# A change to a kernel

A Trainium2 kernel in raw Bass. Each change is traced through the code before it is run; then its result is given, and at the end why.

## The inputs

From the reference program:

~~~python
D_MODEL = 1024
BATCH = 1
SEQ = 256
DEPTH = 1
HEAD_DIM = 64
SWA_HEADS = 8
SWA_KV_HEADS = 2
SWA_WINDOW = 128
SWA_BLOCK = 128
RNN_WIDTH = D_MODEL
RNN_BLOCKS = 16
RNN_BLOCK_WIDTH = RNN_WIDTH // RNN_BLOCKS
RNN_CONV = 4
RGLRU_C = 8.0
MOBA_HEADS = 8
MOBA_BLOCK = 256
MOBA_TOPK = 3
NUM_BUCKETS = 32
MAX_DISTANCE = 2048
D_FF = 2816
FFN_CONV = 3
RMS_EPS = 1e-6
NEG_INF = -1e30
N_BRANCH = 3
SWA_Q = SWA_HEADS * HEAD_DIM
SWA_KV = SWA_KV_HEADS * HEAD_DIM
MOBA_W = MOBA_HEADS * HEAD_DIM
IN_WIDTHS = (SWA_Q, SWA_KV, SWA_KV, RNN_WIDTH, RNN_WIDTH, MOBA_W, MOBA_W, MOBA_W, N_BRANCH * D_MODEL)
IN_OFFSETS = tuple(sum(IN_WIDTHS[:i + 1]) for i in range(len(IN_WIDTHS) - 1))
D_IN = sum(IN_WIDTHS)
D_MIX = SWA_Q + RNN_WIDTH + MOBA_W
DEPTH_2 = 2
CHUNK = 64
MEM_LEN = 256
HEAD_GROUP = 64
A_WIDTH = 384
B_WIDTH = 320
C_WIDTH = 320
MIX_WIDTH = A_WIDTH + B_WIDTH + C_WIDTH
N_MIX_GROUPS = MIX_WIDTH // HEAD_GROUP
C_GROUPS = C_WIDTH // HEAD_GROUP
A_KERNEL = 31
X_HEADS = 4
def setup_inputs(seed=0):
    out = dict(first_inputs(seed))
    for name, value in second_inputs(seed + 1).items():
        if name != "x":
            out[name + "_2"] = value
    return out
def setup_inputs(seed=0):
    import zlib
    import numpy as np
    out = dict(_drawn_inputs(seed))
    spreads = {}
    factors = {'norm_mix': 2.819,
     'qnorm_a': 4.773,
     'knorm_a': 8.0,
     'sinks': 5.302,
     'rnn_conv_b': 4.051,
     'rnn_gate_a_b': 8.0,
     'rnn_gate_x_b': 8.0,
     'qnorm_c': 6.119,
     'knorm_c': 8.0,
     'ffn_conv_b': 4.348,
     'ln_a_g_2': 3.002,
     'ln_a_b_2': 3.082,
     'ln_c_g_2': 3.085,
     'ln_c_b_2': 4.079,
     'norm_x_g_2': 7.356,
     'norm_mem_g_2': 4.947,
     'norm_final_g_2': 8.449,
     'norm_ffn_g_2': 3.677}
    for name, (base, spread) in spreads.items():
        noise = np.random.default_rng([zlib.crc32(name.encode()), seed]).standard_normal(out[name].shape)
        drawn = base * np.exp(spread * noise) if base else spread * noise
        out[name] = __import__('jax').numpy.asarray(drawn.astype(out[name].dtype))
    for name, factor in factors.items():
        out[name] = (out[name] * factor).astype(out[name].dtype)
    return out
~~~

## The kernel

This version passes the check below. Parts that the changes do not touch are left out, as marked.

~~~python
from contextlib import ExitStack
import numpy as np
import concourse.bass as bass
from concourse import mybir
ALU = mybir.AluOpType
ACT = mybir.ActivationFunctionType
F32 = mybir.dt.float32
F32R = mybir.dt.float32r
U32 = mybir.dt.uint32
I32 = mybir.dt.int32
AX_X = mybir.AxisListType.X
P = 128
T = 256
TB = T // P
# ... lines 15 to 17 left out
NHEAD = 16
# ... lines 19 to 31 left out
BAND = 384
# ... lines 33 to 59 left out
N_VEC0_DMAS = sum(VROW[name] < P for name, _ in VEC)
# ... lines 61 to 70 left out
def plan(w):
# ... lines 72 to 74 left out
    def dense(stage, src, cols, reader, kchunks=DC, k0=0):
        slots = []
        for c0 in range(0, kchunks, 8):
            n = min(8, kchunks - c0)
            parts, at = [], 0
            for col, width in cols:
# ... lines 81 to 86 left out
    def modulator(n=1):
        for _ in range(n):
# ... lines 89 to 103 left out
    dense("va", w_in, [(VA, 128)], "act")
    for j in range(2):
        dense("vc", w_in, [(VC + j * 256, 256)], "act")
# ... lines 107 to 148 left out
                groups.append(("up2", [(slot, 8)], "dve"))
            for j in range(4):
                dense("down2", w["ffn_w_down_2"][0], [(j * 256, 256)], "dve", FC)
    return groups
def build_program(nc, w, onehot, out, bias_dram):
    groups = plan(w)
    first_slot, at = [], 0
    for _, slots, _ in groups:
        first_slot.append(at)
        at += len(slots)
    n_dense = at
    stage_groups = {}
    for g, (stage, _, _) in enumerate(groups):
        stage_groups.setdefault(stage, []).append(g)
    order, pair_seq, reads_at = [], {}, {}
    count = {"act": 0, "dve": 0}
    for g, (_, _, reader) in enumerate(groups):
        if reader:
            count[reader] += 1
            reads_at[g] = count[reader]
            pair_seq[g] = len(order)
            order.append(g)
    landed_at, total, size_of, plain_no, split_no, slot_of = {}, [0] * RAW, {}, {}, {}, []
    def raw_of(n):
        return RING + n if n < RAW - RING else (n - (RAW - RING)) % RING
    n = 0
    for stage, slots, reader in groups:
        for parts, _ in slots:
            if reader is None:
                plain_no[n] = len(plain_no)
            else:
                split_no[n] = len(split_no)
                slot_of.append(n)
            total[raw_of(n)] += 16 * len(parts)
            landed_at[n] = total[raw_of(n)]
            size_of[n] = 256 * max(p[1] + p[2] for p in parts)
            n += 1
    n_split = len(split_no)
    bands = nc.dram_tensor("bias_bands", (NHEAD, P, BAND), F32).ap()
    mod_slots = [first_slot[g] for g in stage_groups["mod"]]
    mod_on_pe = (0, 2, 5, 7)
    pe_no = {j: i for i, j in enumerate(mod_on_pe)}
    dve_mods = [j for j in range(24) if j not in mod_on_pe]
    dve_no = {j: i for i, j in enumerate(dve_mods)}
    column_no = {j: i for i, j in enumerate([1, 3, 4, 0, 2, 5, 6, 7, *range(8, 24)])}
    def moe_raw(k):
        return RING + k % RAW if k % RAW < RAW - RING else raw_of(n_dense + k % RAW - (RAW - RING))
    ctx = ExitStack()
    with ctx:
        def sb(name, shape, dt=F32):
            return ctx.enter_context(nc.sbuf_tensor(name, shape, dt))
        sems = {}
        def sem(name):
            if name not in sems:
                sems[name] = ctx.enter_context(nc.semaphore(name))
            return sems[name]
        raw = sb("raw", [P, RAW, SLOT])
        whi = sb("whi", [P, SPLIT, SLOT], F32R)
        wlo = sb("wlo", [P, SPLIT, SLOT], F32R)
        xT = sb("xT", [P, DC, T])
        hh = sb("hh", [P, DC, T], F32R)
        hl = sb("hl", [P, DC, T], F32R)
        with nc.sbuf_tensor("opf", [P, 2, 24 * T], F32) as opf:
            pass
        oph = sb("oph", [P, 24, T], F32R)
        opl = sb("opl", [P, 24, T], F32R)
        work = sb("work", [P, DC, T])
        arena = sb("arena", [P, 5888])
        vec = sb("vec", [P, N_VEC])
        mod = sb("mod", [P, 48])
        gain = sb("gain", [P, DC])
        coef = sb("coef", [P, DC])
        tiny = sb("tiny", [P, 8, DC])
        cact = sb("cact", [P, DC])
        rt = sb("rt", [P, T])
        ident = sb("ident", [P, P])
        ones = sb("ones", [P, P])
# ... lines 226 to 231 left out
        misc = ctx.enter_context(nc.psum_tensor("misc", [P, 4, 512], F32))
# ... lines 233 to 254 left out
        relb = arena[0:32, 2400:2400 + NHEAD]
        brow = arena[0:NHEAD, 2560:2560 + 512]
        x_tok = work[:, :, :].rearrange("p a b -> p (a b)").rearrange("p (i d) -> p i d", i=TB)
        qa, ka, qc, kc = aview(0, 4, T), aview(1024, 2, T), aview(1536, 4, T), aview(2560, 4, T)
        va, vc = aview(3584, TB, 128), aview(3840, TB, 512)
# ... lines 260 to 263 left out
        pt_buf = [work[:, 4:6, :].rearrange("p a b -> p (a b)")[:, 0:384],
                  aview(4864, 384)]
        bias_buf = [work[:, 6, :], work[:, 7, :]]
# ... lines 267 to 317 left out
        def att_bank(i):
            return misc[:, 3, 0:T]
# ... lines 320 to 326 left out
        def _(sp):
# ... lines 328 to 331 left out
            for _, slots, _ in groups:
                for parts, _ in slots:
# ... lines 334 to 380 left out
        def _(pool):
# ... lines 382 to 392 left out
            def vector_loads():
# ... lines 394 to 411 left out
                    flat = w[name]
                    dims = "abc"[:len(flat.shape) - 1]
                    if len(flat.shape) == 1:
                        flat = flat.rearrange("(r p) -> r p", p=P)
                    elif len(flat.shape) == 2:
                        flat = flat.rearrange("a (r p) -> (a r) p", p=P)
                    else:
                        flat = flat.rearrange("a b (r p) -> (a b r) p", p=P)
                    done = 0
                    while done < rows:
                        q = r + done
                        k = min(rows - done, P - q % P)
                        pool.dma_start(stage_rows[q % P:q % P + k, q // P, :], flat[done:done + k, :])\
                            .then_inc(sem("vec_landed" if q >= P else "vec0_landed"), 16)
                        done += k
                pool.dma_start(oh, onehot).then_inc(sem("table_landed"), 16)
                pool.dma_start(relb, w["rel_bias"]).then_inc(sem("table_landed"), 16)
                pool.dma_start(sinks[:], bass.AP(w["sinks"].tensor, 0, [[0, P], [1, 8]])).then_inc(sem("table_landed"), 16)
            vector_loads()
            link(pool.memset(hsel[:], 0.0))
            link(pool.memset(hsel[0:64, 0:162:32], 1.0))
            link(pool.memset(hsel[64:128, 1:162:32], 1.0))
            link(pool.memset(spread[:], 1.0))
            for b in range(4):
                rows = spread[32 * b:32 * b + 32, :]
                link(pool.affine_select(out=rows, in_=rows, compare_op=ALU.is_ge, fill=0.0, base=512 * b,
                                        pattern=[[1, 512]], channel_multiplier=-64))
                link(pool.affine_select(out=rows, in_=rows, compare_op=ALU.is_ge, fill=0.0, base=63 - 512 * b,
                                        pattern=[[-1, 512]], channel_multiplier=64))
            pool.memset(consts[:, 2:3], 0.0).then_inc(sem("tables_ready"), 1)
            pool.wait_ge(sem("mod_direct"), 1)
            pool.wait_ge(sem("mod_summed"), 1)
            pool.memset(xrp[:, :, 0:3], 0.0).then_inc(sem("xr_padded"), 1)
            for k, name in enumerate(("rnn_gate_a_w", "rnn_gate_x_w")):
                for half in range(2):
                    src = w[name][0].rearrange("(t h) c d -> h c t d", h=2)
                    pool.dma_start(gw[64 * half:64 * half + 64, k], src[half]).then_inc(sem("gate_w_landed"), 16)
            pool.wait_ge(sem("brow_ready"), 2)
            pool.dma_start(bands, brow[:, 0:BAND].unsqueeze(1).to_broadcast([NHEAD, P, BAND])).then_inc(sem("bands_stored"), 16)
            pool.wait_ge(sem("bands_stored"), 16)
            pool.wait_ge(sem("rnn_ob_lo"), 2)
            for h in range(NHEAD):
                if h >= 2:
                    pool.wait_ge(sem("att_max"), 2 * (h - 1))
                pool.dma_start(bias_buf[h % 2], bass.AP(bands.tensor, h * P * BAND + P - 1, [[BAND - 1, P], [1, T]]))\
                    .then_inc(sem(f"bias_landed{h % 2}"), 16)
            for l in range(2):
                pool.wait_ge(sem("dve_read"), reads_at[stage_groups[("down", "down2")[l]][-1]])
                link(pool.memset(yap[:, :, 0:30], 0.0))
                pool.memset(prod[:, :, 0:2], 0.0).then_inc(sem("mix_padded"), 1)
                pool.wait_ge(sem("h_lo"), DC * (NORM[f"mix{l}"] + 1))
                pool.dma_start(m_tok, w["mem_2"][0].rearrange("(i p) d -> p i d", p=P)).then_inc(sem("mem_landed"), 16)
                pool.wait_ge(sem("mem_turned"), 4 * (l + 1))
                pool.dma_start(wsl, w["gmlp_ws_2"][l].rearrange("g i j -> i g j")).then_inc(sem("ws_landed"), 16)
                pool.wait_ge(sem("ws_landed"), 16 * (l + 1))
                pool.wait_ge(sem("mix_padded"), l + 1)
                pool.memset(wsl[0:64, :, 64:128], 0.0).then_inc(sem("ws_masked"), 1)
                pool.wait_ge(sem("mix_v_normed"), 3 * (l + 1))
                for k in range(3):
                    for half in range(2):
                        g = 2 * k - 1 + half
                        if g < 0:
                            continue
                        pool.dma_start(gb[64 * half:64 * half + 64, k, :],
                                       bass.AP(w["gmlp_b_2"].tensor, (l * 5 + g) * P, [[0, 64], [1, P]]))\
                            .then_inc(sem("gb_landed"), 16)
            pool.dma_start(rw[:], w["moe_router_2"][0].rearrange("(c p) e -> p c e", p=P)).then_inc(sem("router_landed"), 16)
            pool.wait_ge(sem("h_scaled"), DC * (NORM["ffn1"] + 1))
            pool.wait_ge(sem("ws_masked"), 2)
            pool.memset(tri, 1.0).then_inc(sem("moe_consts"), 1)
            pool.wait_ge(sem("moe_consts"), 1)
            pool.affine_select(out=tri, in_=tri, compare_op=ALU.is_gt, fill=0.0, base=0, pattern=[[1, P]],
                               channel_multiplier=-1).then_inc(sem("moe_consts"), 1)
            pool.wait_ge(sem("moe_consts"), 2)
            pool.iota(iota, pattern=[[1, P]], base=0, channel_multiplier=0,
                      allow_small_or_imprecise_dtypes=True).then_inc(sem("moe_consts"), 1)
        @block.scalar
        def _(act):
            st = {"hi": 0}
            def ahead(i):
                while st["hi"] <= min(i, n_split - 1):
                    i_, n = st["hi"], slot_of[st["hi"]]
                    st["hi"] += 1
# ... lines 495 to 506 left out
            def norm(name, src, after, shift=None):
                k = NORM[name]
                for j in range(4):
                    g = stage_groups[after][j]
                    ahead(split_no[first_slot[g]] + len(groups[g][1]) + 1)
                    act.wait_ge(sem("dve_read"), reads_at[g])
# ... lines 513 to 563 left out
            for j, g in enumerate(stage_groups["xr"]):
                ps = split_group(g)
                act.copy(xrp[:, 2 * j:2 * j + 2, 3:3 + T], ps).then_inc(sem("act_read"), 1)
            for j, g in enumerate(stage_groups["yr"]):
                ps = split_group(g)
                act.copy(yg[:, 2 * j:2 * j + 2, :], ps).then_inc(sem("act_read"), 1)
# ... lines 570 to 575 left out
            def decay_tanh():
# ... lines 577 to 580 left out
                act.wait_ge(sem("act_read"), reads_at[stage_groups["yr"][-1]])
# ... lines 582 to 594 left out
            act.wait_ge(sem("bands_stored"), 16)
            i = 0
            for stage, dst in tiles:
                for j, g in enumerate(stage_groups[stage]):
# ... lines 599 to 606 left out
                    act.copy(dst[:, 2 * j:2 * j + 2, :], ps).then_inc(sem("act_read"), 1)
                    if i in (3, 4):
                        inner(i - 3)
                    if i in (5, 6):
                        hidden_out(i - 5)
                    i += 1
            for j, g in enumerate(stage_groups["va"]):
                ps = split_group(g)
                act.copy(va, ps[:, :, 0:P]).then_inc(sem("act_read"), 1)
            act.wait_ge(sem("qk_ss"), 7)
            act.activation(rt[:], misc[:, 0, 0:T], ACT.Sqrt, bias=consts[:, 0:1], scale=1.0 / HD)\
                .then_inc(sem("root_ready"), 1)
            def values_out(j):
                ps = split_group(stage_groups["vc"][j])
                act.copy(vc[:, :, j * 256:(j + 1) * 256], ps).then_inc(sem("act_read"), 1)
            def expo(h):
                b, s = h % 2, small[:, h % 2]
                act.wait_ge(sem("att_negmax"), h + 1)
                act.activation(s_buf[b][:, 0:P], s_buf[b][:, 0:P], ACT.Exp, bias=s[:, 2:3], accum_out=s[:, 4:5])\
                    .then_inc(sem("att_exp"), 1)
                act.activation(s_buf[b][:, P:384], s_buf[b][:, P:384], ACT.Exp, bias=s[:, 3:4], accum_out=s[:, 5:6])\
                    .then_inc(sem("att_exp"), 1)
                if h < 8:
                    act.activation(s[:, 6:8], s[:, 2:4], ACT.Exp, bias=sinks[:, h:h + 1]).then_inc(sem("att_exp"), 1)
            def turned(h):
                act.wait_ge(sem("att_pt"), h + 1)
                if h >= 2:
                    act.wait_ge(sem("att_o"), h - 1)
                act.copy(pt_buf[h % 2], misc[:, 2, 0:384]).then_inc(sem("att_pt_sb"), 1)
            def out_high(i):
                act.wait_ge(sem("att_o"), 2 * i + 2)
                chunk = i if i < 4 else 8 + i
                act.copy(oph[:, chunk], att_bank(i)).then_inc(sem("att_out_hi"), 1)
            def gate(i):
                ps = split_group(stage_groups["g"][i])
                act.activation(g_tanh(*divmod(i, 3)), ps, ACT.Tanh, scale=0.5).then_inc(sem("act_read"), 1)
            values_out(0)
            act.wait_ge(sem("rnn_ob_lo"), 2)
            expo(0)
            for h in range(NHEAD):
                if h + 1 < NHEAD:
                    expo(h + 1)
                if h == 0:
                    values_out(1)
                turned(h)
                if h % 2 == 0 and h >= 2:
                    out_high(h // 2 - 1)
                ahead_of(beside[h], 2 if h < 12 else 3)
                if 1 <= h <= 12:
                    gate(h - 1)
            out_high(7)
            for j in range(4):
                ahead_of(stage_groups["branch_c"][j])
                act.wait_ge(sem("merged_f"), j + 1)
                act.activation(oph[:, 16 + 2 * j:18 + 2 * j, :], mrg[:, j % 2], ACT.Copy, scale=0.5).then_inc(sem("merged_hi"), 1)
            norm("ffn", xT, "w_out", shift=24)
            ups = stage_groups["up"]
            fw, fb = VROW["ffn_conv_w"], VROW["ffn_conv_b"]
            for j in range(FC + 2):
                if j < FC:
                    ps = group(ups[j])
                    if j >= 3:
                        act.wait_ge(sem("u_ready"), j - 2)
                    for m in range(2):
                        act.activation(acc[:, j % 3, m], ps[:, m], ACT.Identity,
                                       scale=vec[:, fw + 88 + 22 * m + j:fw + 89 + 22 * m + j],
                                       bias=vec[:, fb + 22 * m + j:fb + 22 * m + j + 1]).then_inc(sem("up_tap2"), 1)
                if 1 <= j <= FC:
                    act.wait_ge(sem("dve_read"), reads_at[ups[j - 1]])
                    act.activation(sg[:, (j - 1) % 3], acc[:, (j - 1) % 3, 0], ACT.Silu).then_inc(sem("up_silu"), 1)
                if j >= 2:
                    act.wait_ge(sem("u_ready"), j - 1)
                    act.copy(oph[:, j - 2], uf[:, (j - 2) % 3]).then_inc(sem("u_hi"), 1)
            for l in range(2):
                norm(f"mix{l}", xT, ("down", "down2")[l])
                for t, g in enumerate(stage_groups[f"mixa{l}"]):
                    ps = group(g)
                    if t == 2:
                        act.wait_ge(sem("dve_read"), reads_at[stage_groups[f"mixa{l}"][0]])
                    act.activation(sgm[:, t % 2], ps[:, 1], ACT.Sigmoid).then_inc(sem("ya_sig"), 1)
                act.wait_ge(sem("mem_landed"), 16 * (l + 1))
                for i in range(TB):
                    act.activation(m_sq[:, i], m_tok[:, i], ACT.Square, accum_out=tiny[:, 0, i:i + 1]).then_inc(sem("mem_sq"), 1)
                act.wait_ge(sem("mem_sq"), 2 * (l + 1))
                act.activation(tiny[:, 1, 0:2], tiny[:, 0, 0:2], ACT.Sqrt, bias=consts[:, 0:1], scale=1.0 / D)\
                    .then_inc(sem("mem_rt"), 1)
                ps = group(stage_groups[f"mix_bg{l}"][0])
                act.copy(y8[:, 3:5, :], ps).then_inc(sem("act_read"), 1)
                ps = group(stage_groups[f"mix_bgcg{l}"][0])
                act.copy(y8[0:64, 5, :], ps[0:64, 0]).then_inc(sem("mix_bg2"), 1)
                act.copy(cg[:, 2, :], ps[:, 1]).then_inc(sem("act_read"), 1)
                ps = group(stage_groups[f"mix_cg{l}"][0])
                act.copy(cg[:, 0:2, :], ps).then_inc(sem("act_read"), 1)
# ... lines 700 to 709 left out
                act.activation(y8[:, 6:8, :], ps, ACT.Gelu_apprx_tanh).then_inc(sem("act_read"), 1)
                ps = group(stage_groups[f"mix_v{l}"][0])
                act.activation(vb[:, 0:2], ps, ACT.Gelu_apprx_tanh).then_inc(sem("act_read"), 1)
# ... lines 713 to 781 left out
                if l == 0:
                    ups2 = stage_groups["up2"]
                    for j in range(FC + 1):
                        if j < FC:
                            ps = group(ups2[j])
                            if j >= 3:
                                act.wait_ge(sem("dve_read"), reads_at[ups2[j - 3]])
                            act.activation(sg[:, j % 3], ps[:, 0], ACT.Silu).then_inc(sem("up2_silu"), 1)
                        if j >= 1:
                            act.wait_ge(sem("dve_read"), reads_at[ups2[j - 1]])
# ... lines 792 to 858 left out
        def _(pe):
# ... lines 860 to 864 left out
            def free_pair(g):
                q = pair_seq[g]
                if q >= PAIRS:
                    before = order[q - PAIRS]
                    pe.wait_ge(sem(f"{groups[before][2]}_read"), reads_at[before])
            def dense_group(g, xh, xl, weights_move=False, width=256, chunk0=0, each_chunk=None, columns=None):
# ... lines 871 to 874 left out
                for k, (_, nch) in enumerate(slots):
# ... lines 876 to 881 left out
                    for m, c in halves:
# ... lines 883 to 887 left out
                        if weights_move:
                            tok = slice(m * P, (m + 1) * P)
                            ins = three(pair[:, q, m, 0:width], wh[:, 0:width], wl[:, 0:width], xh[:, x, tok],
                                        xl[:, x, tok], start, stop, True)
                        else:
                            col = slice(m * P, (m + 1) * P)
# ... lines 894 to 963 left out
            pe.matmul(misc[0:NHEAD, 3, 0:T], relb, oh, start=True, stop=True).then_inc(sem("pe_start"), 1)
            def gates(t):
# ... lines 966 to 968 left out
                for k in range(2):
                    for half in range(2):
                        p = slice(64 * half, 64 * half + 64)
# ... lines 972 to 977 left out
                dense_group(g, hh, hl)
                if j >= 1:
                    gates(2 * j - 2)
                    gates(2 * j - 1)
            qk_groups = stage_groups["qa"] + stage_groups["ka"] + stage_groups["qc"] + stage_groups["kc"]
            pe.wait_ge(sem("tables_ready"), 1)
            def qk_squares(i):
                pe.wait_ge(sem("qk_sq"), i + 1)
                for m in range(2):
                    t = 2 * i + m
                    ins = pe.matmul(misc[:, 0, 0:T], hsel[:, 32 - 2 * t:160 - 2 * t], qk_sq[:, i % 2, m],
                                    start=(t == 0), stop=(t == 13))
                ins.then_inc(sem("qk_ss"), 1)
            for i, g in enumerate(qk_groups):
                dense_group(g, hh, hl)
                if i == 0:
                    gates(DC - 2)
                    gates(DC - 1)
                if i >= 1:
                    qk_squares(i - 1)
            dense_group(stage_groups["va"][0], hh, hl, weights_move=True, width=P)
            qk_squares(6)
            def spread_roots(tiles):
                for t in tiles:
                    if t % 2 == 0 and t >= 8:
                        pe.wait_ge(sem("qk_normed"), t - 2)
                    rows = slice(32 * (t // 4), 32 * (t // 4) + 32)
                    ins = pe.matmul(spread_bank(t), spread[rows, (t % 4) * P:(t % 4 + 1) * P], rt[rows, :], start=True, stop=True)
                    if t % 2:
                        ins.then_inc(sem("qk_spread"), 1)
            dense_group(stage_groups["vc"][0], hh, hl, weights_move=True)
            def operands(h):
                half = slice(64 * (h % 2), 64 * (h % 2) + 64)
                if h < 8:
                    return qa[half, h // 2], ka[half, h // 4], va[:, :, 64 * (h // 4):64 * (h // 4) + 64]
                h -= 8
                return qc[half, h // 2], kc[half, h // 2], vc[:, :, 64 * h:64 * h + 64]
            def scores(h):
                q, k, _ = operands(h)
                if h >= 2:
                    pe.wait_ge(sem("att_max"), 2 * (h - 1))
                pe.wait_ge(sem("qk_normed"), 6 if h < 8 else 14)
                for i, (qb, kb) in enumerate(((0, 0), (1, 0), (1, 1))):
                    ins = pe.matmul(misc[:, h % 2, i * P:(i + 1) * P], q[:, qb * P:(qb + 1) * P], k[:, kb * P:(kb + 1) * P],
                                    start=True, stop=True)
                ins.then_inc(sem("att_scores"), 1)
            pe.wait_ge(sem("qk_rs"), 1)
            pe.wait_ge(sem("tables_ready"), 1)
            spread_roots(range(6))
            scores(0)
            scores(1)
            spread_roots(range(6, 10))
            dense_group(stage_groups["vc"][1], hh, hl, weights_move=True)
            spread_roots(range(10, 14))
            pe.wait_ge(sem("qk_normed"), 14)
            for h in range(NHEAD):
                pe.wait_ge(sem("att_p"), 2 * (h + 1))
                if h >= 1:
                    pe.wait_ge(sem("att_pt_sb"), h)
                for i in range(3):
                    ins = pe.transpose(misc[:, 2, i * P:(i + 1) * P], s_buf[h % 2][:, i * P:(i + 1) * P], ident[:])
                ins.then_inc(sem("att_pt"), 1)
                if h + 2 < NHEAD:
                    scores(h + 2)
                if h < 12:
                    dense_group(beside[h], hh, hl)
                else:
                    pe.wait_ge(sem("rnn_ob_lo"), 2)
                    dense_group(beside[h], oph, opl, chunk0=4)
                    pe.wait_ge(sem("att_out_lo"), 4)
                    dense_group(stage_groups["branch_a"][h - 12], oph, opl)
                pe.wait_ge(sem("att_pt_sb"), h + 1)
                if 1 <= h <= 12:
                    mod_columns(7 + h)
                i = h // 2
                if h % 2 == 0 and i >= 1:
                    pe.wait_ge(sem("att_out_lo"), i)
                if h in (0, 8):
                    pe.wait_ge(sem("act_read"), reads_at[stage_groups["va"][0] if h == 0 else stage_groups["vc"][1]])
                _, _, v = operands(h)
                half = slice(64 * (h % 2), 64 * (h % 2) + 64)
                o = att_bank(i)
                pe.matmul(o[half], v[:, 0], pt_buf[h % 2][:, 0:T], start=True, stop=False)
                pe.matmul(o[half, P:T], v[:, 1], pt_buf[h % 2][:, T:384], start=False, stop=True).then_inc(sem("att_o"), 1)
            pe.wait_ge(sem("att_out_lo"), 8)
            for g in stage_groups["branch_c"]:
                dense_group(g, oph, opl, chunk0=12)
            into_norm("w_out", "ffn", oph, opl, chunk0=16, each_chunk=lambda x: (sem("merged_lo"), (x - 16) // 2 + 1))
            for i, g in enumerate(stage_groups["up"]):
                dense_group(g, hh, hl, each_chunk=h_chunk(1) if i == 0 else None)
            into_norm("down", "mix0", oph, opl, each_chunk=lambda c: (sem("u_lo"), c + 1),
                      columns={0: {1: 20, 2: 21}, 1: {0: 22, 1: 23}})
            for l in range(2):
                k0 = NORM[f"mix{l}"]
                first = True
                for stage in ("mixa", "mix_bg", "mix_bgcg", "mix_cg", "mix_bin", "mix_binuv", "mix_u", "mix_v"):
                    for g in stage_groups[f"{stage}{l}"]:
                        dense_group(g, hh, hl, each_chunk=h_chunk(k0) if first else None)
                        first = False
                    if stage == "mix_bgcg":
                        pe.wait_ge(sem("mem_scaled"), 2 * (l + 1))
                        for c in range(DC):
                            for i in range(TB):
                                ins = pe.transpose(misc[:, c // 2, (c % 2) * T + i * P:(c % 2) * T + (i + 1) * P],
                                                   m_tok[:, i, c * P:(c + 1) * P], ident[:])
                            if c % 2:
                                ins.then_inc(sem("mem_turned"), 1)
                def keys(j):
                    dense_group(stage_groups[f"xk{l}"][j], oph, opl)
                def values(j):
                    dense_group(stage_groups[f"xv{l}"][j], oph, opl, weights_move=True)
                pe.wait_ge(sem("mem_lo"), DC * (l + 1))
                pe.wait_ge(sem("act_read"), reads_at[stage_groups[f"mix_v{l}"][0]])
                def over_v(src, bank, name):
                    pe.matmul(misc[:, bank, 0:T], ones[64:128, :], src[64:128, 0], start=True, stop=False)
                    pe.matmul(misc[:, bank, 0:T], ones[:], src[:, 1], start=False, stop=False)
                    pe.matmul(misc[:, bank, 0:T], ones[:], src[:, 2], start=False, stop=True).then_inc(sem(name), 1)
                over_v(vb, 0, "means_summed")
                keys(0)
                pe.wait_ge(sem("mix_sq"), 3 * l + 1)
                over_v(sq3, 1, "squares_summed")
                keys(1)
                pe.wait_ge(sem("mix_v_normed"), 3 * (l + 1))
# ... lines 1101 to 1136 left out
                for c in range(DC):
                    rows = slice(32 * (c // 4), 32 * (c // 4) + 32)
# ... lines 1139 to 1156 left out
                pe.wait_ge(sem("dve_read"), reads_at[stage_groups[f"xq{l}"][-1]])
# ... lines 1158 to 1223 left out
            def moe_expert(e, u, p):
                E, Q = e + NE * p, e + (NE + 1) * p
                def gate_or_up(j, kind):
                    for half in range(2):
# ... lines 1228 to 1230 left out
                        for c in range(4):
                            x = slice((4 * half + c) * P, (4 * half + c + 1) * P)
                            col = slice(c * 512, (c + 1) * 512)
# ... lines 1234 to 1244 left out
                def down(j):
# ... lines 1246 to 1248 left out
                    for half in range(2):
# ... lines 1250 to 1252 left out
                        for c in range(2):
                            x = slice((2 * half + c) * P, (2 * half + c + 1) * P)
                            for m in range(2):
                                col = slice(c * D + m * 512, c * D + (m + 1) * 512)
# ... lines 1257 to 1311 left out
        def _(dve):
# ... lines 1313 to 1357 left out
            def mod_slot(j):
                n = mod_slots[j]
                dve.wait_ge(sem(f"landed{raw_of(n)}"), landed_at[n])
                i = dve_no[j]
                if i >= 2:
                    dve.wait_ge(sem("mod_columns"), column_no[dve_mods[i - 2]] + 1)
                for c in range(DC):
                    row = raw[:, raw_of(n), c * 256:(c + 1) * 256]
                    if c == 0:
                        ins = dve.tensor_scalar(macc[:, i % 2], row, cact[:, 0:1], None, ALU.mult)
                    else:
                        ins = dve.scalar_tensor_tensor(macc[:, i % 2], row, cact[:, c:c + 1], macc[:, i % 2], ALU.mult, ALU.add)
                    if c < DC - 1:
                        link(ins)
                    else:
                        ins.then_inc(sem("mod_summed"), 1)
# ... lines 1374 to 1380 left out
            link(dve.memset(brow, NEG))
            dve.wait_ge(sem("c_ready"), 1)
            mod_slot(1)
            mod_slot(3)
            mod_slot(4)
# ... lines 1386 to 1389 left out
            mod_slot(6)
# ... lines 1391 to 1411 left out
            link(dve.tensor_copy(brow[:, 0:T], misc[0:NHEAD, 3, 0:T]))
            dve.memset(brow[0:8, 0:WIN], NEG).then_inc(sem("brow_ready"), 2)
# ... lines 1414 to 1433 left out
            for t in range(DC):
                x = xrp[:, t]
                if t % 2 == 0:
                    ahead_of(stage_groups["yr"][t // 2])
                    dve.wait_ge(sem("act_read"), reads_at[stage_groups["xr"][t // 2]])
# ... lines 1439 to 1459 left out
            def rnn_scan(half):
                q, wm = slice(4 * half, 4 * half + 4), wmul[half]
# ... lines 1462 to 1471 left out
            def rnn_low(half):
                q = slice(4 * half, 4 * half + 4)
# ... lines 1474 to 1483 left out
            ahead_of(stage_groups["va"][0])
            rnn_low(1)
            ahead_of(stage_groups["vc"][0], 0)
# ... lines 1487 to 1489 left out
            dve.wait_ge(sem("act_read"), reads_at[stage_groups["kc"][-1]])
# ... lines 1491 to 1495 left out
            def peak(h):
                b, s = h % 2, small[:, h % 2]
                dve.wait_ge(sem("att_scores"), h + 1)
                dve.wait_ge(sem(f"bias_landed{h % 2}"), 16 * (h // 2 + 1))
                if h >= 2:
                    dve.wait_ge(sem("att_pt"), h - 1)
                floor = sinks[:, h:h + 1] if h < 8 else NEG
                dve.tensor_tensor_reduce(s_buf[b][:, 0:P], misc[:, b, 0:P], bias_buf[b][:, P:T], 1.0, floor, ALU.add, ALU.max,
                                         s[:, 0:1]).then_inc(sem("att_max"), 1)
                dve.tensor_tensor_reduce(s_buf[b][:, P:384], misc[:, b, P:384], bias_buf[b], 1.0, floor, ALU.add, ALU.max,
                                         s[:, 1:2]).then_inc(sem("att_max"), 1)
                dve.wait_ge(sem("att_max"), 2 * h + 2)
                dve.tensor_scalar(s[:, 2:4], s[:, 0:2], -1.0, None, ALU.mult).then_inc(sem("att_negmax"), 1)
            def normalised(h):
                b, s = h % 2, small[:, h % 2]
                dve.wait_ge(sem("att_exp"), 3 * (h + 1) if h < 8 else 24 + 2 * (h - 7))
                if h < 8:
                    link(dve.tensor_tensor(s[:, 4:6], s[:, 4:6], s[:, 6:8], ALU.add))
                link(dve.reciprocal(s[:, 6:8], s[:, 4:6]))
                dve.tensor_scalar(s_buf[b][:, 0:P], s_buf[b][:, 0:P], s[:, 6:7], None, ALU.mult).then_inc(sem("att_p"), 1)
                dve.tensor_scalar(s_buf[b][:, P:384], s_buf[b][:, P:384], s[:, 7:8], None, ALU.mult).then_inc(sem("att_p"), 1)
            def out_low(i):
                chunk = i if i < 4 else 8 + i
                dve.wait_ge(sem("att_out_hi"), i + 1)
                low(opl[:, chunk], att_bank(i), oph[:, chunk], "att_out_lo")
            def gated_branch(j, k):
                g = stage_groups[("branch_a", "branch_b", "branch_c")[k]][j]
                dve.wait_ge(sem("slot_used"), split_no[first_slot[g]] + 1)
                dve.wait_ge(sem("act_read"), reads_at[stage_groups["g"][3 * j + k]])
                dst = mrg[:, j % 2] if k == 2 else g_tanh(j, k)
                dve.scalar_tensor_tensor(dst, g_tanh(j, k), 1.0, pair[:, pair_seq[g] % PAIRS, :, 0:T], ALU.add, ALU.mult)\
                    .then_inc(sem("dve_read"), 1)
            def branches(j):
                gated_branch(j, 1)
                gated_branch(j, 0)
                dve.wait_ge(sem("dve_read"), reads_at[stage_groups["branch_a"][j]])
                link(dve.tensor_tensor(g_tanh(j, 0), g_tanh(j, 0), g_tanh(j, 1), ALU.add))
            dve.wait_ge(sem("table_landed"), 48)
            qk_norm(range(6))
            peak(0)
            peak(1)
            ahead_of(stage_groups["vc"][1], 0)
            qk_norm(range(6, 10))
            normalised(0)
            ahead_of(beside[0], 0)
            qk_norm(range(10, 14))
            for h in range(NHEAD):
                if h >= 1:
                    if h + 1 < NHEAD:
                        peak(h + 1)
                    normalised(h)
                if h >= 13:
                    branches(h - 13)
                ahead_of(beside[h], 1 if h < 12 else 2)
                if h % 2 == 0 and h >= 2:
                    out_low(h // 2 - 1)
                if h < 12:
                    mod_slot(8 + h)
            branches(3)
            out_low(7)
            modulation(8, 20)
            for j, g in enumerate(stage_groups["branch_c"]):
                ahead_of(g, 1)
                if j >= 2:
                    dve.wait_ge(sem("merged_hi"), j - 1)
                    dve.wait_ge(sem("merged_lo"), j - 1)
                gated_branch(j, 2)
                dve.wait_ge(sem("dve_read"), reads_at[g])
                dve.tensor_tensor(mrg[:, j % 2], mrg[:, j % 2], g_tanh(j, 0), ALU.add).then_inc(sem("merged_f"), 1)
                dve.wait_ge(sem("merged_hi"), j + 1)
                dve.scalar_tensor_tensor(opl[:, 16 + 2 * j:18 + 2 * j, :], mrg[:, j % 2], 0.5,
                                         oph[:, 16 + 2 * j:18 + 2 * j, :].bitcast(F32), ALU.mult, ALU.subtract).then_inc(sem("merged_lo"), 1)
            for j, g in enumerate(stage_groups["w_out"]):
                add_modulated(g, j, 16)
            nf = VROW["norm_ffn"]
            link(dve.scalar_tensor_tensor(gain[:], mod[:, 32:40], 1.0, vec[:, nf:nf + DC], ALU.add, ALU.mult))
            norm("ffn", xT, lambda c: gain[:, c:c + 1], shift=24)
            ups = stage_groups["up"]
            for j in range(FC + 2):
                if j < FC:
                    ps = group(ups[j])
                    dve.wait_ge(sem("up_tap2"), 2 * (j + 1))
                    for k, back in ((1, 1), (0, 2)):
                        for m in range(2):
                            a = acc[:, j % 3, m]
                            last = k == 0 and m == 1
                            ins = dve.scalar_tensor_tensor(a[:, back:], ps[:, m, 0:T - back],
                                                           col("ffn_conv_w", 44 * k + 22 * m + j), a[:, back:], ALU.mult, ALU.add)
                            if last:
                                ins.then_inc(sem("dve_read"), 1)
                            elif m == 1:
                                link(ins)
                    dve.wait_ge(sem("dve_read"), reads_at[ups[j]])
                if 1 <= j <= FC:
                    i = j - 1
                    dve.wait_ge(sem("up_silu"), i + 1)
# ... lines 1592 to 1599 left out
            mod_slot(20)
            mod_slot(21)
            ahead(down + 3)
            mod_slot(22)
            ahead(down + 4)
            mod_slot(23)
# ... lines 1606 to 1611 left out
            for l in range(2):
# ... lines 1613 to 1618 left out
                dve.wait_ge(sem("dve_read"), reads_at[g])
# ... lines 1620 to 1647 left out
                dve.wait_ge(sem("act_read"), reads_at[stage_groups[f"mix_cg{l}"][0]])
# ... lines 1649 to 1684 left out
                dve.wait_ge(sem("dve_read"), reads_at[stage_groups[f"mix_binuv{l}"][0]])
                dve.wait_ge(sem("mix_bg2"), l + 1)
                for t in range(3):
                    p = slice(0, 128) if t < 2 else slice(0, 64)
# ... lines 1689 to 1694 left out
                for t in range(3):
                    p = slice(0, 128) if t else slice(64, 128)
                    ps = misc[p, 2 + t // 2, (t % 2) * T:(t % 2 + 1) * T].rearrange("p (i s) -> p i s", i=TB)
                    tmp = vb[p, t].rearrange("p (i s) -> p i s", i=TB)
                    link(dve.tensor_tensor(tmp, ps, gb[p, t, :].unsqueeze(1).to_broadcast([p.stop - p.start, TB, P]), ALU.add))
# ... lines 1700 to 1809 left out
            def placed(dst, e, weighted, name):
                for i in range(TB):
                    if weighted:
                        ins = dve.tensor_scalar(dst[:, i], iota, rankm[:, i, bass.ds(e, 1)], comb[:, i, bass.ds(e, 1)],
                                                ALU.is_equal, ALU.mult)
                    else:
                        ins = dve.tensor_scalar(dst[:, i], iota, rankm[:, i, bass.ds(e, 1)], None, ALU.is_equal)
# ... lines 1817 to 1888 left out
def lay_out(nc, inputs):
    arrays, w = {}, {}
    for name in _INS:
        a = np.ascontiguousarray(inputs[name])
        arrays[f"in_{name}_dram"] = a
        w[name] = nc.dram_tensor(f"in_{name}_dram", a.shape, mybir.dt.from_np(a.dtype), kind="ExternalInput").ap()
    arrays["bucket_onehot_dram"] = bucket_onehot()
    onehot = nc.dram_tensor("bucket_onehot_dram", (32, T), F32, kind="ExternalInput").ap()
    out = nc.dram_tensor("out_0_dram", (1, T, D), F32, kind="ExternalOutput").ap()
    bias_dram = nc.dram_tensor("bias_rows", (NHEAD, 512), F32).ap()
# ... lines 1899 to 1907 left out
~~~

## The check

Each version is built for the chip and then run in the instruction-level simulator with its race detector on. The run must end, and the outputs must be finite and agree with the reference within bounds. A version can fail by a data race, a semaphore race, a deadlock, NaN or inf, wrong values, a read of memory that it has not written, or a refusal by the build. The simulator fills memory that was never written with NaN and refuses most reads of bytes that still belong to an earlier tile.

## Change 1, to the kernel above

~~~diff
--- before.py
+++ after.py
@@ -184,7 +184,7 @@
             size_of[n] = 256 * max(p[1] + p[2] for p in parts)
             n += 1
     n_split = len(split_no)
-    bands = nc.dram_tensor("bias_bands", (NHEAD, P, BAND), F32).ap()
+    bands = nc.dram_tensor("bias_bands", (NHEAD, BAND), F32).ap()
     mod_slots = [first_slot[g] for g in stage_groups["mod"]]
     mod_on_pe = (0, 2, 5, 7)
     pe_no = {j: i for i, j in enumerate(mod_on_pe)}
@@ -447,13 +447,13 @@
                     src = w[name][0].rearrange("(t h) c d -> h c t d", h=2)
                     pool.dma_start(gw[64 * half:64 * half + 64, k], src[half]).then_inc(sem("gate_w_landed"), 16)
             pool.wait_ge(sem("brow_ready"), 2)
-            pool.dma_start(bands, brow[:, 0:BAND].unsqueeze(1).to_broadcast([NHEAD, P, BAND])).then_inc(sem("bands_stored"), 16)
+            pool.dma_start(bands, brow[:, 0:BAND]).then_inc(sem("bands_stored"), 16)
             pool.wait_ge(sem("bands_stored"), 16)
             pool.wait_ge(sem("rnn_ob_lo"), 2)
             for h in range(NHEAD):
                 if h >= 2:
                     pool.wait_ge(sem("att_max"), 2 * (h - 1))
-                pool.dma_start(bias_buf[h % 2], bass.AP(bands.tensor, h * P * BAND + P - 1, [[BAND - 1, P], [1, T]]))\
+                pool.dma_start(bias_buf[h % 2], bass.AP(bands.tensor, h * BAND + P - 1, [[-1, P], [1, T]]))\
                     .then_inc(sem(f"bias_landed{h % 2}"), 16)
             for l in range(2):
                 pool.wait_ge(sem("dve_read"), reads_at[stage_groups[("down", "down2")[l]][-1]])
~~~

### Trace

1. Hunks, in order.
 - Hunk 1: the DRAM tensor `bands` shrinks from `(NHEAD, P, BAND)` to `(NHEAD, BAND)`, so 16 x 384 fp32.
 - Hunk 2, store: the broadcast over P goes. The source is `brow[:, 0:BAND]`, [16, 384] in `arena`. The increment on `bands_stored` stays 16.
 - Hunk 2, load: the offset goes from `h * P * BAND + P - 1` to `h * BAND + P - 1`, and the partition step from `BAND - 1` to `-1`. The destination `bias_buf[h % 2]` and the semaphore `bias_landed{h % 2}` are unchanged.

2. Store shapes. `brow = arena[0:NHEAD, 2560:2560 + 512]`, so `brow[:, 0:BAND]` is 16 partitions of 384 contiguous fp32. The destination is [16, 384], the same shape and dtype. There is no cast, and a plain copy on the gpsimd queue is legal. Each of the 16 rows is 1536 bytes in one run. Shapes agree.

3. Who writes the stored bytes? `link(dve.memset(brow, NEG))` covers all 512 columns. Then `brow[:, 0:T]` is copied from PSUM, and `dve.memset(brow[0:8, 0:WIN], NEG)` increments `brow_ready` by 2. The pool queue waits for `brow_ready` >= 2. Columns 256 to 383 hold NEG from the first memset. Every stored column is written before it is read, and every element of the new `bands` is written by the store.

4. Are the load values the same? Formerly, partition p and column t read address h*128*384 + 127 + 383p + t. That is row p of head h at column 127 - p + t, and each row p was a copy of `brow[h]`. Now the address is h*384 + 127 - p + t, the same column of the only copy.
 - h=0, p=0: columns 127 to 382.
 - h=0, p=1: columns 126 to 381.
 - h=0, p=127: columns 0 to 255.
 - h=7, p=64: 2688 + 63 = 2751 up to 3006, inside head 7's 2688 to 3071.
 - h=15, p=127 starts at 5760; p=0 ends at 5760 + 382 = 6142, below 6144.
 No row leaves its head, and every value equals the old one.

5. Store before load. Could a load overtake the store, since both are on the gpsimd queue? The Trainium skill's DMA page says that DMAs on one queue are not ordered and that the full increment shows the data has landed. `pool.wait_ge(sem("bands_stored"), 16)` lies between them. One DMA still makes the only increment, so 16 means complete. That closes it for DRAM.

6. Reuse of `brow`. The other printed waiter is `act.wait_ge(sem("bands_stored"), 16)`, ahead of the copies into the qa, ka and later tiles that share `arena`. `qc` covers columns 1536 to 2559, and `kc` 2560 to 3583 overlaps `brow`. The smaller store completes sooner, but the wait is still on the completed read of `brow`. No order rested on the store being slow.

7. Double buffer. For h >= 2 the pool waits for `att_max` >= 2*(h-1).
 - h=2 waits for 2: both peaks of head 0 have finished with `bias_buf[0]`.
 - h=9 waits for 16: heads 0 to 7 are done.
 - h=15 waits for 28: head 13, the last user of buffer 1, is done.
 `peak(h)` waits for `bias_landed{h % 2}` >= 16*(h//2+1). Head 15 needs 128 from eight loads on parity 1. Could two loads on one parity be in flight and fill that count? Load h+2 starts only after peak h, which waited for load h in full. The count is sound. The first write into `bias_buf` (work chunks 6 and 7) still follows `rnn_ob_lo` >= 2.

8. Is the new source pattern legal? It is [[-1, 128], [1, 256]] on DRAM. The negative step is in the outer dimension and the inner run is contiguous: 128 runs of 1024 bytes, not single elements. Rows overlap in the source, and the DMA page says that a source may repeat. The destination names each element once, with 128 partitions in dim 0. The rule on partition steps concerns SBUF and PSUM operands, not DRAM. Descriptors carry plain addresses, so a descending start needs nothing more from the engine. Descriptor counts are far below any limit. The Trainium skill does not say whether a negative outer step on a DRAM source is accepted in a DMA. The former skew, step `BAND - 1` through 128 copies, avoided such a step, which leaves a doubt about a builder check. No printed line shows a refusal, so the doubt stays as risk.

9. Remaining uses. The only printed users of `bands` are the declaration, the store and the load, and all three moved together. The parameter `bias_dram` is not touched. Nothing grows in SBUF or PSUM, and no wait was removed.

10. Weighing. Values, bounds and orders all hold. The riskiest new access is the descending load; step 4's range 0 to 6142 bounds it, and `pool.wait_ge(sem("bands_stored"), 16)` orders it. A build refusal of the negative step is the only remaining way to fail. The forecast is a pass.

Verdict before the run: it passes the check (chance of passing: 66 in 100).

### Result

The version was refused by the build.

~~~text
ValueError: I-1365: neuron-cc cannot compile the DMA traced at kernel.py:456. Its source access pattern on bias_bands is [[-1, 128], [1, 256]] ([step, count] in elements, after Bass reshaped it to match the other side), starting at element 127. Dim 0 has a step of -1, and only a later dim may step backwards through DRAM. Issue one DMA for each step of dim 0, or copy in forward order and reorder afterwards (a matmul with a flipped identity reverses the partitions of finite values).
  line 1906, in kernel: r = _run(nc, [arrays], core_ids=[0])
~~~

## Trying a fix

Step 8's doubt is the fault: the changed load's `[[-1, P], [1, T]]`, start 127 at h=0, steps backwards in dim 0. Column 127-p+t must fall with p, so one forward row cannot serve. Reversing `brow` into R[c]=B[382-c] makes both steps +1; `peak` then reads `bias_buf` backwards.

~~~diff
--- before.py
+++ after.py
@@ -454,5 +454,5 @@
                 if h >= 2:
                     pool.wait_ge(sem("att_max"), 2 * (h - 1))
-                pool.dma_start(bias_buf[h % 2], bass.AP(bands.tensor, h * BAND + P - 1, [[-1, P], [1, T]]))\
+                pool.dma_start(bias_buf[h % 2], bass.AP(bands.tensor, h * BAND, [[1, P], [1, T]]))\
                     .then_inc(sem(f"bias_landed{h % 2}"), 16)
             for l in range(2):
@@ -1410,6 +1410,7 @@
             dve.wait_ge(sem("pe_start"), NV + 1)
             dve.wait_ge(sem("consts_ready"), 1)
-            link(dve.tensor_copy(brow[:, 0:T], misc[0:NHEAD, 3, 0:T]))
-            dve.memset(brow[0:8, 0:WIN], NEG).then_inc(sem("brow_ready"), 2)
+            link(dve.tensor_copy(brow[:, BAND - 1 - T:BAND - 1],
+                                 bass.AP(misc[:, 3, 0:T].tensor, 3 * 512 + T - 1, [[4 * 512, NHEAD], [-1, T]])))
+            dve.memset(brow[0:8, BAND - 1 - WIN:BAND - 1], NEG).then_inc(sem("brow_ready"), 2)
             dve.wait_ge(sem("act_start"), 2)
             link(dve.tensor_scalar(tiny[:, 2], tiny[:, 1], 2.0, None, ALU.add))
@@ -1501,7 +1502,10 @@
                     dve.wait_ge(sem("att_pt"), h - 1)
                 floor = sinks[:, h:h + 1] if h < 8 else NEG
-                dve.tensor_tensor_reduce(s_buf[b][:, 0:P], misc[:, b, 0:P], bias_buf[b][:, P:T], 1.0, floor, ALU.add, ALU.max,
+                held = work[:, 6 + b, :].tensor
+                near = bass.AP(held, (6 + b) * T + P - 1, [[DC * T, P], [-1, P]])
+                full = bass.AP(held, (6 + b) * T + T - 1, [[DC * T, P], [-1, T]])
+                dve.tensor_tensor_reduce(s_buf[b][:, 0:P], misc[:, b, 0:P], near, 1.0, floor, ALU.add, ALU.max,
                                          s[:, 0:1]).then_inc(sem("att_max"), 1)
-                dve.tensor_tensor_reduce(s_buf[b][:, P:384], misc[:, b, P:384], bias_buf[b], 1.0, floor, ALU.add, ALU.max,
+                dve.tensor_tensor_reduce(s_buf[b][:, P:384], misc[:, b, P:384], full, 1.0, floor, ALU.add, ALU.max,
                                          s[:, 1:2]).then_inc(sem("att_max"), 1)
                 dve.wait_ge(sem("att_max"), 2 * h + 2)
~~~

The load now reads R[p+t'], indices 0 to 382 of each head, with positive steps. Reading t'=255-t returns B[127-p+t], the old value. The single-copy `bands`, all waits, counts and allocations stay. The new risk is the hand-built vector operands with step -1 in their free dimension: the builder may refuse their form or the tensor attribute. Their partition steps are exact rows, 2048 elements in both tensors, so a pass is likely. Chance of passing: 80 in 100.

The patched version passed the check.

The run confirms that the build accepts the forward load and the vector operands with a step of -1, and that the outputs agree; the patched version was not run on a chip. The patch cures the fault for the check and adds no order. The 16 x 384 `bands` and the plain store stay; of the change, only the descending load is given up. The try's sentence that "one forward row cannot serve" is too strong: the message names two other ways that keep the row forward, one DMA for each step of dim 0, or a copy in forward order whose partitions are reversed afterwards. The three places must move together; no run tested one alone. No other printed load needs mending.

## Why change 1 failed

The rule comes from the build's message: in a DRAM access pattern a negative step in dim 0 is refused, and a later dim may step backwards. The values and bounds of the changed load were sound; only the form of the pattern was not accepted.

Before the change the same skew was reached with a forward step of `BAND - 1`, 383 elements: each partition moved on to the next of the 128 copies and one column back.

On a chip. The build refuses this version, so no program exists and nothing reaches a chip.

The trace in hindsight. Step 8 went wrong. It put the question, "a negative outer step on a DRAM source", and saw that the `BAND - 1` skew "avoided such a step", then left it as risk because "No printed line shows a refusal". It also asserted, with no source, that "a descending start needs nothing more from the engine". The evidence in the printed code was that the passing kernel stores 128 copies of every row, 16 x 128 x 384 elements, and the one printed load of them uses a positive step of 383 to get a shift of -1 column per partition. Those copies make sense if a direct -1 was not accepted. The code does not prove that, but it was reason to give a refusal by the build more weight.

Step 10 named a build refusal as the only remaining way to fail, and still forecast a pass. The address ranges of step 4 and the orders in steps 5 and 7 hold. The patched version keeps those waits and passed, so the refusal hid no second fault that the check finds.

To carry over. Check the sign of dim 0's step in any DRAM pattern of a DMA, after Bass has reshaped it to match the other side, for instance when a skewed load through repeated rows becomes one through a single copy: the build refuses a negative one, even when every address is in bounds. Storing the row reversed can make the step positive, if the reader then walks the loaded tile backwards.
